# A change to a kernel

A Trainium2 kernel in Tile. Each change is traced through the code before it is run; then its result is given, and at the end why.

## The inputs

From the reference program:

~~~python
D_MODEL = 1024
BATCH = 1
SEQ = 256
DEPTH = 4
N_MIXERS = 3
N_HEADS = 16
HEAD_DIM = 64
ATTN_SCALE = HEAD_DIM ** -0.5
BLOCK = 128
NUM_BUCKETS = 32
MAX_DISTANCE = 2048
RMS_EPS = 1e-6
NEG_INF = -1e30
FORCE_SCORE = 1e9
DIL_CONFIGS = ((128, 1), (512, 4), (2048, 16))
N_DIL = len(DIL_CONFIGS)
A_IN = N_DIL * 3 * N_HEADS * HEAD_DIM
B_KV_HEADS = 2
B_WINDOW = 128
B_IN = (N_HEADS + 2 * B_KV_HEADS) * HEAD_DIM
C_KV_HEADS = 2
CMP_BLOCK = 32
CMP_STRIDE = 16
SEL_BLOCK = 64
N_SELECT = 16
C_WINDOW = 512
CMP_HIDDEN = 256
C_IN = N_HEADS * HEAD_DIM + 6 * C_KV_HEADS * HEAD_DIM + 3 * N_HEADS
D_FF = 2816
CONV_WIDTH = 3
N_A = (DEPTH + 2) // 3
N_B = (DEPTH + 1) // 3
N_C = DEPTH // 3
kernel_name = 'hybrid_dilated_sink_nsa_trunk'
_drawn_inputs = setup_inputs
def setup_inputs(seed: int = 0) -> dict:
    key = jax.random.key(seed)
    ks = jax.random.split(key, 17)
    HQ = N_HEADS * HEAD_DIM
    def nrm(k, shape, scale):
        return jax.random.normal(k, shape, jnp.float32) * scale
    return {
        'x': nrm(ks[0], (BATCH, SEQ, D_MODEL), 1.0),
        'rel_table': nrm(ks[1], (NUM_BUCKETS, N_HEADS), 0.3),
        'norm_gains': 1.0 + nrm(ks[2], (DEPTH, 4, D_MODEL), 0.05),
        'a_w_in': nrm(ks[3], (N_A, D_MODEL, A_IN), D_MODEL ** -0.5),
        'a_w_o': nrm(ks[4], (N_A, HQ, D_MODEL), HQ ** -0.5),
        'b_w_in': nrm(ks[5], (N_B, D_MODEL, B_IN), D_MODEL ** -0.5),
        'b_sinks': nrm(ks[6], (N_B, N_HEADS), 0.5),
        'b_w_o': nrm(ks[7], (N_B, HQ, D_MODEL), HQ ** -0.5),
        'c_w_in': nrm(ks[8], (N_C, D_MODEL, C_IN), D_MODEL ** -0.5),
        'c_cmp_pos': nrm(ks[9], (N_C, 2, CMP_BLOCK, HEAD_DIM), 0.1),
        'c_cmp_w1': nrm(ks[10], (N_C, 2, CMP_BLOCK * HEAD_DIM, CMP_HIDDEN), (CMP_BLOCK * HEAD_DIM) ** -0.5),
        'c_cmp_w2': nrm(ks[11], (N_C, 2, CMP_HIDDEN, HEAD_DIM), CMP_HIDDEN ** -0.5),
        'c_w_o': nrm(ks[12], (N_C, HQ, D_MODEL), HQ ** -0.5),
        'ffn_w_up': nrm(ks[13], (DEPTH, D_MODEL, 2 * D_FF), D_MODEL ** -0.5),
        'ffn_conv_w': nrm(ks[14], (DEPTH, CONV_WIDTH, 2 * D_FF), 0.5),
        'ffn_conv_b': nrm(ks[15], (DEPTH, 2 * D_FF), 0.01),
        'ffn_w_down': nrm(ks[16], (DEPTH, D_FF, D_MODEL), D_FF ** -0.5),
    }
def setup_inputs(seed=0):
    import zlib
    import numpy as np
    out = dict(_drawn_inputs(seed))
    spreads = {}
    factors = {'ffn_conv_b': 3.01}
    for name, (base, spread) in spreads.items():
        noise = np.random.default_rng([zlib.crc32(name.encode()), seed]).standard_normal(out[name].shape)
        drawn = base * np.exp(spread * noise) if base else spread * noise
        out[name] = __import__('jax').numpy.asarray(drawn.astype(out[name].dtype))
    for name, factor in factors.items():
        out[name] = (out[name] * factor).astype(out[name].dtype)
    return out
~~~

## The kernel

This version passes the check below. Parts that the changes do not touch are left out, as marked.

~~~python
import math
from contextlib import ExitStack
import numpy as np
import concourse.bass as bass
import concourse.tile as tile
from concourse import mybir
from concourse.masks import make_identity
F32 = mybir.dt.float32
F32R = mybir.dt.float32r
BF16 = mybir.dt.bfloat16
AF = mybir.ActivationFunctionType
ALU = mybir.AluOpType
AX = mybir.AxisListType
PSUM = bass.MemoryType.PSUM
DRAM = bass.MemoryType.DRAM
P = 128
D = 1024
KB = D // P
S = 256
H = 16
HD = 64
NPAIR = H // 2
DEPTH = 4
N_MIXERS = 3
D_FF = 2816
NFF = D_FF // P
NUM_BUCKETS = 32
MAX_DISTANCE = 2048
EPS = 1e-6
BIG = 1e30
DILATIONS = ((128, 1), (512, 4), (2048, 16))
ROW_B, ROW_C, NROW = 1024, 1408, 1792
SCALE = 0.125
UNIT = 1024
U = 1
EVERY = 1
HOLD = 8
AHEAD = 8
ACT_LAG = 3
RAW = 4
ROWS = [slice(0, 64), slice(64, P)]
TILES = [slice(0, P), slice(P, S)]
TURNS = [slice(0, S, 2), slice(1, S, 2)]
WBUFS = 6
TUNED = {'DUPM': 'pool', 'EVC2': '0', 'EVC3': '0', 'CS': 'gg', 'CM': '13', 'BM': '13', 'FREE': '0', 'EVB1': '0', 'EVB4': '0', 'EVC1': '0', 'EVC4': '0', 'EVF': '0', 'BS': 'gv', 'AS': 'vv', 'AEV': '3', 'TAIL': '2', 'CH1': '1', 'CR4': '0', 'CR6': '0', 'BR4': '0', 'BR6': '1', 'XF': '5', 'XA': '3', 'XB': '3', 'XC': '2', 'PFH': '1', 'WARM': '0', 'RG': 'V', 'ORD': '1', 'E1': '3', 'G1': '1', 'X1': '1', 'GATE': 'G', 'CH0': '0', 'CW0': '9', 'CW1': '9', 'PB': '6', 'PTB': '4', 'VHB': '0', 'VHC': '0', 'BPO': '4', 'CPO': '4', 'BLAG': '1', 'CLAG': '1', 'FDB': 'v', 'FDC': 'v', 'FD': 'v', 'FDL': 'v', 'QB': '5', 'VB': '3', 'PA': '8', 'BA': '2', 'AO': '0', 'AQ': '3', 'AV': '0'}
XF = int(TUNED.get("XF", "3"))
XA = int(TUNED.get("XA", "3"))
XB = int(TUNED.get("XB", "3"))
XC = int(TUNED.get("XC", "2"))
def EV(x):
    return int(TUNED.get("EV" + x, "0" if x == "F" else "1"))
BB = int(TUNED.get("BB", "4"))
FREE = int(TUNED.get("FREE", "1"))
TAIL = int(TUNED.get("TAIL", "2"))
ORD = int(TUNED.get("ORD", "1"))
GATE = TUNED.get("GATE", "D")
PB = int(TUNED.get("PB", "8"))
PTB = int(TUNED.get("PTB", "2"))
VB = int(TUNED.get("VB", "3"))
QBUFS = int(TUNED.get("QB", "6"))
def opt(name, default):
    return TUNED.get(name, default)
MIXER = [i % N_MIXERS for i in range(DEPTH)]
def unit_cols(w, cols):
    return w[:, cols].reshape(KB, P, -1).transpose(1, 0, 2).reshape(P, -1)
def tok_units(w):
    n = w.shape[1]
    k = UNIT // n
    blocks = w.reshape(KB, P, n).transpose(1, 0, 2)
    return [blocks[:, i : i + k].reshape(P, -1) for i in range(0, KB, k)]
def a_units(w_in, w_o):
    HQ = H * HD
    out = []
    def qk(hp):
        for g in range(3):
            for i in range(2):
                c0 = (g * 3 + i) * HQ + hp * P
                out.append(unit_cols(w_in, slice(c0, c0 + P)))
    def v(hp, groups):
        for g in groups:
            c0 = (g * 3 + 2) * HQ + hp * P
            both = w_in[:, c0 : c0 + 2 * P].reshape(KB, P, 2 * P).transpose(1, 0, 2)
            for half in range(2):
                out.append(both[:, 4 * half : 4 * half + 4].reshape(P, -1))
    for hp in (0, 2, 4):
        v(hp, (0,))
    for hp in range(NPAIR):
        qk(hp)
        if hp in (0, 2, 4):
            v(hp, (1, 2))
    v(NPAIR - 2, range(3))
    out += [w_o[k * P : (k + 1) * P] for k in range(KB)]
    return out
def pair_cols(r):
    return np.concatenate([np.arange(r * HD, (r + 1) * HD), np.arange((8 + r) * HD, (9 + r) * HD)])
def b_units(w_in, w_o):
    HQ = H * HD
    out = tok_units(w_in[:, np.concatenate([pair_cols(r) for r in range(4)])])
    out += tok_units(w_in[:, HQ : HQ + 2 * P])
    out += [unit_cols(w_in, pair_cols(r)) for r in range(4, NPAIR)]
    out += [w_o[pair_cols(r)] for r in range(NPAIR)]
    return out
def c_units(w_in, w1, w_o):
    HQ = H * HD
# ... lines 105 to 111 left out
    for i in range(2):
        blocks = w1[i].reshape(16, P, 256)
        for c in range(4):
            out.append(blocks[4 * c : 4 * c + 4].transpose(1, 0, 2).reshape(P, -1))
    out += [unit_cols(w_in, pair_cols(r)) for r in range(4, NPAIR)]
    out += [w_o[pair_cols(r)] for r in range(NPAIR)]
    return out
def ff_units(w_up, w_down):
    out = tok_units(np.concatenate([w_up[:, c : c + P] for c in (0, D_FF, P, D_FF + P)], 1))
    out += tok_units(np.concatenate([w_up[:, c : c + P] for c in (2 * P, D_FF + 2 * P)], 1))
    for i in range(3, NFF):
        out.append(unit_cols(w_up, slice(i * P, (i + 1) * P)))
        out.append(unit_cols(w_up, slice(D_FF + i * P, D_FF + (i + 1) * P)))
    out += [w_down[k * P : (k + 1) * P] for k in range(NFF)]
    return out
def pack_weights(t, layers):
    units = []
    for i in layers:
        j = i // N_MIXERS
        if MIXER[i] == 0:
            units += a_units(t["a_w_in"][j], t["a_w_o"][j])
        elif MIXER[i] == 1:
            units += b_units(t["b_w_in"][j], t["b_w_o"][j])
        else:
            units += c_units(t["c_w_in"][j], t["c_cmp_w1"][j], t["c_w_o"][j])
        units += ff_units(t["ffn_w_up"][i], t["ffn_w_down"][i])
    if len(units) % U:
        units.append(np.zeros_like(units[0]))
    n = len(units) // U
    packed = np.empty((n, P, U, UNIT), np.float32)
    for k, u in enumerate(units):
        packed[k // U, :, k % U] = u
    return packed.reshape(n, P, U * UNIT)
def pack_conv(conv_w, conv_b):
    both = np.concatenate([conv_w, conv_b[:, None]], 1)
    return both.reshape(DEPTH, 4, 2, NFF, P).transpose(0, 4, 3, 2, 1).reshape(DEPTH, P, NFF * 8)
def t5_bucket(d):
    max_exact = NUM_BUCKETS // 2
    df = np.maximum(d, 1).astype(np.float32)
    large = max_exact + (
        np.log(df / np.float32(max_exact)) / np.float32(math.log(MAX_DISTANCE / max_exact)) * np.float32(NUM_BUCKETS - max_exact)
    ).astype(np.int32)
    large = np.minimum(large, NUM_BUCKETS - 1)
    return np.where(d < max_exact, d, large)
# ... lines 156 to 175 left out
    slot = (np.arange(P)[:, None] // 16 == np.arange(8)[None]).astype(np.float32)
    return onehot, np.concatenate([mask_c, any_c, slot], 1).copy()
def halves(first, end):
    cut = max(first, end - 2)
    return [(k, h) for k in range(first, cut) for h in range(2)] + [(k, h) for h in range(2) for k in range(cut, end)]
class Trunk:
    def __init__(self, ctx, tc, ins, out, layers):
        self.tc, self.nc, self.ctx, self.ins, self.out, self.layers = tc, tc.nc, ctx, ins, out, layers
        nc = self.nc
        def pool(name, bufs=1, space=None):
            kw = {} if space is None else {"space": space}
            return ctx.enter_context(tc.tile_pool(name=name, bufs=bufs, **kw))
        self.const = pool("const")
        self.work = pool("work")
        self.small = pool("small", 6)
        self.wpool = pool("weights")
        self.dram = pool("scratch", 1, DRAM)
        self.psum = pool("psum", 1, PSUM)
        self.unit = 0
        self.behind = []
        self.marks = []
        self.defer = None
        self.pre = []
        self.bounds = {}
        self.att_layer = None
        self.pool_every = 0
        self.vhi = 0
    def ps_mm(self, name):
        return self.psum.tile([P, 512], F32, tag="mm", bufs=2, name=name)
    def ps_one(self, name):
        return self.psum2.tile([P, 512], F32, tag="one", bufs=2, name=name)
    def ps_big(self, name):
        return self.psum2.tile([P, 2, 512], F32, tag="big", bufs=1, name=name)
    def ps_tr(self, name):
        return self.psum.tile([P, 512], F32, tag="tr", bufs=2, name=name)
    def ps_ot(self, name):
        return self.psum.tile([P, 512], F32, tag="ot", bufs=2, name=name)
    def ps_y(self, t, name):
        if t == 1 and self.two_banks:
            y = self.ps_big(f"y1_{name}")
            return [y[:, i] for i in range(2)]
        return [(self.ps_mm, self.ps_one)[t](f"y{t}_{i}_{name}") for i in range(2)]
    def split(self, hi, lo, src, engine=None, vh=False):
        if vh:
            self.nc.vector.tensor_copy(hi, src)
        else:
            self.nc.scalar.activation(hi, src, AF.Copy)
        return (engine or self.nc.vector).tensor_tensor(lo, src, hi.bitcast(F32), op=ALU.subtract)
    def load(self, c):
        raw = self.wpool.tile([P, U * UNIT], F32, tag="raw", bufs=RAW, name=f"raw{c}")
        self.nc.sync.dma_start(raw, self.ins["weights"][c])
        return raw
    def next_unit(self, pool=None):
        if self.pre:
            return self.pre.pop(0)
        nc = self.nc
        u = self.unit
        if u in self.at_unit:
            self.at_unit.pop(u)()
        self.unit += 1
        c, j = divmod(u, U)
        self.behind = [x for x in self.behind if u < x[0] + x[2]]
        self.bounds[u] = [ins for first, others, _ in self.behind if u >= first for ins in others]
        with ExitStack() as ctx:
            for ins in self.bounds.pop(u - RAW, ()):
                if self.defer is None:
                    ctx.enter_context(self.tc.issue_after(ins))
            if j == 0:
                self.raw = self.ahead.pop(0) if self.ahead else self.load(c)
        pool, bufs = pool or (self.wpool, WBUFS)
        hi = pool.tile([P, UNIT], F32R, tag="wh", bufs=bufs, name=f"wh{u}")
        lo = pool.tile([P, UNIT], F32R, tag="wl", bufs=bufs, name=f"wl{u}")
        with ExitStack() as ctx:
            for ins in self.bounds[u]:
                if self.defer is None:
                    ctx.enter_context(self.tc.issue_after(ins))
            gp = self.pool_every and u % self.pool_every == 0
            vh = self.vhi and u % self.vhi == 0
            raw = self.raw[:, j * UNIT : (j + 1) * UNIT]
            if self.defer is not None:
                nc.scalar.activation(hi, raw, AF.Copy)
                self.defer.append(lambda: nc.vector.tensor_tensor(lo, raw, hi.bitcast(F32), op=ALU.subtract))
            else:
                self.split(hi, lo, raw, nc.gpsimd if gp else None, vh)
        return hi, lo
    def mm3(self, out, lhs, rhs, start, stop):
        lh, ll = lhs
        rh, rl = rhs
        mm = self.nc.tensor.matmul
        mm(out, lh, rh, start=start, stop=False)
        mm(out, lh, rl, start=False, stop=False)
        return mm(out, ll, rh, start=False, stop=stop)
    def setup(self):
        nc, ins = self.nc, self.ins
        self.h = [self.const.tile([P, D], F32, name=f"h{t}") for t in range(2)]
# ... lines 271 to 283 left out
        self.ident = self.const.tile([P, P], F32, name="ident")
        make_identity(nc, self.ident)
        self.neg_half = self.const.tile([P, 1], F32, name="neg_half")
        nc.gpsimd.memset(self.neg_half, -0.5)
        return gain
    def bias_setup(self):
# ... lines 290 to 292 left out
        self.rows = self.dram.tile([H, NROW], F32, name="rows")
        with self.tc.tile_pool(name="setup", bufs=1) as sp:
            onehot = sp.tile([64, NROW], F32, name="onehot")
            nc.sync.dma_start(onehot, ins["onehot"])
            table = sp.tile([64, 32], F32, name="table")
            nc.gpsimd.memset(table, 1.0)
            nc.sync.dma_start(table[:NUM_BUCKETS, :H], ins["rel_table"])
            rows = sp.tile([H, NROW], F32, name="rows_sb")
# ... lines 301 to 306 left out
    def toeplitz(self, dst, head, first, *dims):
        base = self.rows[0:1, 0:1]
        dims = dims or ([1, P], [1, dst.shape[-1]])
        src = bass.AP(base.tensor, base.offset + head * NROW + first, [list(x) for x in dims])
        self.nc.sync.dma_start(dst, src)
    def rstd(self, ms, name):
        nc = self.nc
        v = self.small.tile([P, 1], F32, tag="v", name=f"v_{name}")
        nc.vector.tensor_scalar(v, ms[:, 0:1], ms[:, 1:2], EPS, op0=ALU.add, op1=ALU.add)
        r = self.small.tile([P, 1], F32, tag="r", name=f"r_{name}")
        self.p_last = nc.gpsimd.tensor_tensor(r, v, self.neg_half, op=ALU.pow)
        return r
    def gain(self, layer, n, place, queue=None):
        pool, tag, bufs = place
        g = pool.tile([P, D], F32, tag=tag, bufs=bufs, name=f"gain{layer}_{n}")
        row = self.ins["norm_gains"][layer, n : n + 1]
        (queue or self.nc.gpsimd).dma_start(g, bass.AP(row.tensor, row.offset, [[0, P], [1, D]]))
        return g
    def square(self, ms, i, x, name):
        junk = self.work.tile([P, 512], BF16, tag="junk", bufs=1, name=f"junk_{name}_{i}")
        return self.nc.scalar.activation(junk, x, AF.Square, scale=D**-0.5, accum_out=ms[:, i : i + 1])
    def post_norm(self, t, y, g, name):
        nc = self.nc
        ms = self.small.tile([P, 2], F32, tag="ms", name=f"ms_{name}")
        z = self.work.tile([P, 2, 512], F32, tag="z", bufs=2, name=f"z_{name}")
        def gained(i):
            nc.vector.tensor_tensor(z[:, i], y[i], g[:, i * 512 : (i + 1) * 512], op=ALU.mult)
# ... lines 334 to 341 left out
    def pre_norm(self, t, g, name):
        nc = self.nc
        ms = self.small.tile([P, 2], F32, tag="ms", name=f"ms_{name}")
        for i in range(2):
            square = self.square(ms, i, self.h[t][:, i * 512 : (i + 1) * 512], name)
        z = self.work.tile([P, D], F32, tag="z", bufs=2, name=f"z_{name}")
        r = self.rstd(ms, name)
        for i in range(2):
            sl = slice(i * 512, (i + 1) * 512)
            last = nc.vector.scalar_tensor_tensor(z[:, sl], in0=self.h[t][:, sl], scalar=r, in1=g[:, sl], op0=ALU.mult, op1=ALU.mult)
        self.last = (square, last)
        return z
# ... lines 354 to 367 left out
    def new_yT(self, name):
        return [self.work.tile([P, KB, S], F32R, tag=f"yT{i}", bufs=1, name=f"yT{i}_{name}") for i in range(2)]
    def proj(self, out, yT, unit):
        hi, lo = (u.rearrange("p (k n) -> p k n", k=KB) for u in unit)
        for k in range(KB):
            last = self.mm3(out, (hi[:, k], lo[:, k]), (yT[0][:, k], yT[1][:, k]), k == 0, k == KB - 1)
        return last
    def proj_tok(self, toks, out, yT, units, nk=4):
        for u, unit in enumerate(units):
            hi, lo = (w.rearrange("p (k n) -> p k n", k=nk) for w in unit)
            for k in range(nk):
                kb = u * nk + k
                x = [y[:, kb, toks] for y in yT]
                last = self.mm3(out, x, (hi[:, k], lo[:, k]), kb == 0, kb == len(units) * nk - 1)
        return last
    def early(self, yT, outs, late, more):
        nc = self.nc
        units = [self.next_unit() for _ in range(6)]
        both = [self.ps_ot(f"early{self.unit}_{t}") for t in range(2)]
        for t in range(2):
            if t == 1:
                late()
            self.proj_tok(TILES[t], both[t], yT, units[:4], 2)
            tok = self.work.tile([P, 512], F32, tag="z", bufs=2, name=f"tok{self.unit}_{t}")
            nc.scalar.activation(tok, both[t], AF.Copy)
            last = self.proj_tok(TILES[t], more[:, t * S : (t + 1) * S], yT, units[4:])
            with self.tc.issue_after(last.ins):
                for n in range(4):
                    nc.tensor.transpose(outs[n][:, t * P : (t + 1) * P], tok[:, n * P : (n + 1) * P], self.ident)
    def turn(self, more, n, after):
        nc = self.nc
        tok = self.work.tile([P, 512], F32, tag="z", bufs=2, name=f"tok{self.unit}")
        tok = tok[:, : 2 * n * P].rearrange("p (t n) -> p t n", t=2)
        nc.scalar.activation(tok, more.rearrange("p (t n) -> p t n", t=2)[:, :, : n * P], AF.Copy)
        out = self.ps_tr(f"turn{self.unit}")
        with ExitStack() as ctx:
# ... lines 404 to 409 left out
    def rows_mm(self, y, xT, unit, half, start, stop):
        sl = slice(half * 512, half * 512 + 512)
        return self.mm3(y[half], xT, (unit[0][:, sl], unit[1][:, sl]), start, stop)
    @staticmethod
    def backwards(x):
        ap = [list(a) for a in x.ap]
        return bass.AP(x.tensor, x.offset + ap[-1][1] - 1, ap[:-1] + [[-1, ap[-1][1]]])
    def stats(self, n, name):
        return [self.small.tile([P, n], F32, tag=f"{w}{n}", bufs=6, name=f"{w}_{name}") for w in ("nm", "den")]
    def exps(self, p, s, bias, st, c, floor=BIG, n=None):
        nc = self.nc
        nm, den = (x[:, c : c + 1] for x in st)
        nc.vector.tensor_tensor_reduce(p if n is None else p[:, :n], s, self.backwards(bias), -SCALE, floor, ALU.add, ALU.min, nm)
        self.marks.append(nc.scalar.activation(p, p, AF.Exp, bias=nm, scale=-1.0, accum_out=den))
    def later(self, mark, n=1):
        self.behind.append((self.unit, [mark.ins], n))
    def scale(self, p, rden, c, more=None, how="v"):
        if how == "a":
            assert more is None
            self.nc.scalar.activation(p, p, AF.Copy, scale=rden[:, c : c + 1])
            return
        eng = self.nc.gpsimd if how == "g" else self.nc.vector
        if more is None:
            eng.tensor_scalar(p, p, rden[:, c : c + 1], None, op0=ALU.mult)
        else:
            eng.tensor_scalar(p, p, rden[:, c : c + 1], more, op0=ALU.mult, op1=ALU.mult)
    def p_transposed(self, parts, name):
        nc = self.nc
        ps = self.ps_tr(f"pT_{name}")
        for i, x in enumerate(parts):
            nc.tensor.transpose(ps[:, i * P : (i + 1) * P], x, self.ident)
        n = len(parts) * P
        pt = self.att.tile([P, 2, self.pt_cols], F32R, tag="pt", bufs=self.pt_bufs, name=f"pt_{name}")
        self.split(pt[:, 0, :n], pt[:, 1, :n], ps[:, :n])
        return pt
    def pv(self, out, v, parts, name, start, stop):
        mm = self.nc.tensor.matmul
        if not self.padded:
            pt = self.p_transposed(parts, name)
            mm(out, v[0], pt[:, :, :S], start=start, stop=False)
            mm(out[:, :, P:], v[1], pt[:, :, S:], start=False, stop=stop)
            return
        pt = self.padded_t(parts, name)
        for kt in range(2):
            sl = slice(0, S) if kt else slice(S, 2 * S)
            for i in range(2):
                mm(out[:, 0], v[kt], pt[i][:, sl], start=start and kt == 0 and i == 0, stop=stop and kt == 1 and i == 1)
    def padded_t(self, parts, name):
        ps = self.ps_tr(f"pT_{name}")
        for i, x in enumerate((parts[2], parts[0], parts[1])):
            self.nc.tensor.transpose(ps[:, i * P : (i + 1) * P], x, self.ident)
        pt = self.pts[self.n_pt % len(self.pts)]
        self.n_pt += 1
        self.split(pt[0][:, P:], pt[1][:, P:], ps[:, : 3 * P])
        return pt
    def fold(self, o, a, ps, name, how):
        nc = self.nc
        me, other = ROWS[a], ROWS[1 - a]
        if self.padded:
            tmp = self.att.tile([P, S], F32, tag="tmp", bufs=2, name=f"tmp_{name}")
# ... lines 470 to 475 left out
        tmp = self.att.tile([P, 2, S], F32, tag="tmp", bufs=int(opt("TB", "1")), name=f"tmp_{name}")
# ... lines 477 to 483 left out
    def att_begin(self, L):
# ... lines 485 to 491 left out
        self.att = self.att_ctx.enter_context(self.tc.tile_pool(name="att", bufs=1))
        self.oT = [self.att.tile([P, NPAIR, S], F32R, name=f"oT{i}") for i in range(2)]
        self.padded = MIXER[L] and opt("PAD" + "ABC"[MIXER[L]], "1") == "1"
        if self.padded:
            self.pts = [[self.att.tile([P, 2 * S], F32R, name=f"pt{n}_{i}") for i in range(2)] for n in range(self.pt_bufs)]
# ... lines 497 to 502 left out
    def p_tiles(self, shapes, name):
        return [self.att.tile([P, *x], F32, tag=f"p{i}", bufs=self.p_bufs, name=f"p{i}_{name}") for i, x in enumerate(shapes)]
    def o_done(self, hp, o, turned=False):
        out = [x[:, hp] for x in self.oT]
        if turned:
            out = [x.rearrange("p (m t) -> p t m", t=2) for x in out]
            o = o.rearrange("p (t m) -> p t m", t=2)
        self.oT_last = self.split(*out, o)
    def out_proj(self, name, more, gains=False, units=()):
        pool = self.att_ctx.enter_context(self.tc.tile_pool(name="more", bufs=1))
        if gains:
            self.prefetch(pool)
        units = list(units)
        y = [None, None]
        def fetch(n):
            while len(units) < n:
                units.append(self.next_unit((pool, more) if len(units) >= NPAIR - more else None))
        self.fetch = fetch
        def part(t, k, half):
            if y[t] is None:
                y[t] = self.ps_y(t, name)
            x = [o[:, k, t * P : (t + 1) * P] for o in self.oT]
            return self.rows_mm(y[t], x, units[k], half, k == 0, k == NPAIR - 1)
        return part, y
    def out_early(self, part, k):
        for half in range(2):
            part(0, k, half)
    def out_done(self, part, y, done, finish):
        for k in range(NPAIR - HOLD):
            for half in range(2):
                part(1, k, half)
        for k, half in halves(done, NPAIR):
            last = part(0, k, half)
        finish(0, y)
        for k, half in halves(NPAIR - HOLD, NPAIR):
            with ExitStack() as ctx:
                if k >= FREE:
                    ctx.enter_context(self.tc.issue_after(self.turned.ins if k >= NPAIR - TAIL else last.ins))
                part(1, k, half)
        finish(1, y)
        self.att_ctx.close()
    def stacked(self, ps):
        nc = self.nc
        x = self.qks[self.n_qk % len(self.qks)]
        self.n_qk += 1
        for a in range(2):
# ... lines 549 to 556 left out
    def mixer_a(self, yT, L, finish, late):
# ... lines 558 to 561 left out
        def proj_qk(hp):
            for g in range(3):
                ps = (self.ps_tr if hp == g == 0 else self.ps_mm)(f"qk{L}_{hp}_{g}")
                for i in range(2):
                    self.proj(ps[:, i * S : (i + 1) * S], yT, self.next_unit())
                qkt[hp, g] = self.stacked(ps)
        def proj_v(jobs, late=None, then=None):
            units = [[self.next_unit() for _ in range(2)] for _ in jobs]
            tiles = [(self.ps_mm, self.ps_mm, self.ps_ot if late else self.ps_mm)[i](f"v{L}_{hp}_{g}") for i, (hp, g) in enumerate(jobs)]
            if late:
                for t in range(2):
                    if t == 1:
                        late()
                    for i in range(len(jobs)):
                        self.proj_tok(TILES[t], tiles[i][:, t * S : (t + 1) * S], yT, units[i])
            for i, (hp, g) in enumerate(jobs):
                if not late:
                    for t in range(2):
                        self.proj_tok((TURNS if g else TILES)[t], tiles[i][:, t * S : (t + 1) * S], yT, units[i])
                v = att.tile([P, 8, P], F32R, tag="v" if g else "v0", bufs=VB if g else 3, name=f"vt{L}_{hp}_{g}")
                self.split(v[:, :, :HD], v[:, :, HD:], tiles[i].rearrange("p (a b) -> p a b", b=HD))
# ... lines 583 to 586 left out
        def logits(hp, a, t):
            name = f"{L}_{hp}_{a}"
            if t == 0:
                probs[hp, a] = [att.tile([P, 4, P], F32, tag="p", bufs=self.p_bufs, name=f"p{name}_{i}") for i in range(2)]
                stats[hp, a] = self.stats(2, name)
            bias = att.tile([P, 4 * P], F32, tag="bias", bufs=int(opt("BA", "3")), name=f"bias{name}_{t}")
            far = bias[:, :S].rearrange("p (g k) -> p g k", g=2)
            head = 2 * hp + a
            self.toeplitz(far, head, 0, (1, P), (S, 2), (1, P))
            self.toeplitz(bias[:, S:], head, 2 * S + t, (2, P), (1, S))
            s = self.ps_big(f"s{name}_{t}").rearrange("p a (u h k) -> p (a u) h k", u=2, h=2)
            for g in range(3):
                x = qkt[hp, g][:, a]
                if g:
                    self.mm_s(s[:, 1 + g], x[:, 0, TURNS[t]], x[:, 1:, TURNS[t]], True, True)
                else:
                    for i in range(2):
                        self.mm_s(s[:, :2, 0], x[:, 0, TURNS[t]], x[:, 1 + i], i == 0, i == 1)
            return s, bias
        def soft(hp, a, t, s, bias):
            p, (nm, den) = probs[hp, a][t], stats[hp, a]
            far = self.backwards(bias[:, :S])
            nc.vector.tensor_tensor(far, s[:, 2:, 1], far, op=ALU.add)
            mn = nm[:, t : t + 1]
            nc.vector.tensor_tensor_reduce(p, s[:, :, 0], self.backwards(bias), -SCALE, BIG, ALU.add, ALU.min, mn)
            self.marks.append(nc.scalar.activation(p, p, AF.Exp, bias=mn, scale=-1.0, accum_out=den[:, t : t + 1]))
        def scaled(hp, a):
            _, den = stats.pop((hp, a))
            nc.vector.reciprocal(den, den)
            for t in range(2):
                self.scale(probs[hp, a][t], den, t, None, opt("AS", "vv")[t])
        def attend_s(hp):
            for a in range(2):
                for t in range(2):
                    soft(hp, a, t, *logits(hp, a, t))
                scaled(hp, a)
        def near_keys(hp, a):
            p = probs[hp, a]
            return self.p_transposed([p[t][:, k] for k in range(2) for t in range(2)], f"{L}_{hp}_{a}_0")
        def near_values(hp, a, ps, pt):
            c = 2 * (hp % 2) + a
            v = [vt[hp, 0][:, 4 * k + c] for k in range(2)]
            pt = pt.rearrange("p h (k t m) -> p h k t m", k=2, t=2)
            nc.tensor.matmul(ps, v[0], pt[:, :, 0], start=True, stop=False)
            nc.tensor.matmul(ps[:, :, :, 64:], v[1], pt[:, :, 1, :, 64:], start=False, stop=False)
        def other_keys(hp, a):
            p = probs.pop((hp, a))
            return self.p_transposed([p[t][:, 2 + g] for g in range(2) for t in range(2)], f"{L}_{hp}_{a}_1")
        def other_values(hp, a, ps, pt):
            c = 2 * (hp % 2) + a
            for g in range(2):
                for t in range(2):
                    x = pt[:, :, (2 * g + t) * P : (2 * g + t + 1) * P]
                    nc.tensor.matmul(ps[:, :, t], vt[hp, 1 + g][:, 4 * t + c], x, start=False, stop=g == t == 1)
        def pv_near(hp, a, ps):
            near_values(hp, a, ps, near_keys(hp, a))
        def pv_far(hp, a, ps):
            other_values(hp, a, ps, other_keys(hp, a))
        def out_tile(hp, a):
            return self.ps_ot(f"ot{L}_{hp}_{a}").rearrange("p (h t m) -> p h t m", h=2, t=2)
        def folded(hp, ots, how):
            o = att.tile([P, S], F32, tag="o", bufs=1, name=f"o{L}_{hp}")
            for a in range(2):
                self.fold(o[ROWS[a]], a, ots[a].rearrange("p h t m -> p h (t m)"), f"{L}_{hp}_{a}", how)
            self.o_done(hp, o, True)
        def attend_pv(hp, how):
            ots = []
            for a in range(2):
                ps = out_tile(hp, a)
                pv_near(hp, a, ps)
                pv_far(hp, a, ps)
                ots.append(ps)
            folded(hp, ots, how)
# ... lines 660 to 662 left out
        qkp = qk_ctx.enter_context(self.tc.tile_pool(name="qk", bufs=1))
        self.qks = [qkp.tile([P, 2, 3, S], F32R, name=f"qk{i}") for i in range(QBUFS)]
# ... lines 665 to 670 left out
        proj_qk(0)
        for hp in range(NPAIR - 2):
            attend_s(hp)
            if hp == 0:
# ... lines 675 to 677 left out
            if hp + 1 in (2, 4):
                proj_v([(hp + 1, 1), (hp + 1, 2)])
        hp, last = NPAIR - 2, NPAIR - 1
        attend_s(hp)
        self.pool_every = int(opt("AQ", "0"))
        proj_qk(last)
        self.pool_every = 0
        units = [self.next_unit() for _ in range(4)]
        with self.tc.manual_schedule(engines={mybir.EngineType.PE, mybir.EngineType.DVE, mybir.EngineType.Activation, mybir.EngineType.Pool}):
            self.defer = []
            tiles = [self.ps_mm(f"v{L}_{hp}_{g}") for g in range(2)]
            turned = {}
            ots = {(k, a): None for k in (hp, last) for a in range(2)}
            def low(n=1):
                for _ in range(n):
                    self.defer.pop(0)()
            def v_part(g, t):
                self.proj_tok((TURNS if g else TILES)[t], tiles[g][:, t * S : (t + 1) * S], yT, units[2 * g : 2 * g + 2])
            def v_split(g):
                v = att.tile([P, 8, P], F32R, tag="v" if g else "v0", bufs=VB if g else 3, name=f"vt{L}_{hp}_{g}")
                self.split(v[:, :, :HD], v[:, :, HD:], tiles[g].rearrange("p (a b) -> p a b", b=HD))
                vt[hp, g] = vt[last, g] = v
            def near(k, a):
                ots[k, a] = out_tile(k, a)
                near_values(k, a, ots[k, a], turned.pop((k, a)))
            def other(k, a):
                other_values(k, a, ots[k, a], turned.pop((k, a)))
            def folding(k, a):
                if a == 0:
                    turned[k] = att.tile([P, S], F32, tag="o", bufs=1, name=f"o{L}_{k}")
                self.fold(turned[k][ROWS[a]], a, ots[k, a].rearrange("p h t m -> p h (t m)"), f"{L}_{k}_{a}", "v")
            units.append(self.next_unit())
            v_part(0, 0)
            soft(last, 0, 0, *logits(last, 0, 0))
            turned[hp, 0] = near_keys(hp, 0)
            low()
            units.append(self.next_unit())
            v_part(0, 1)
            x = logits(last, 0, 1)
            v_split(0)
            soft(last, 0, 1, *x)
            tiles.append(self.ps_mm(f"v{L}_{hp}_2"))
            turned[hp, 1] = near_keys(hp, 1)
            low()
            v_part(1, 0)
            soft(last, 1, 0, *logits(last, 1, 0))
            near(hp, 0)
            turned[hp, 0] = other_keys(hp, 0)
            held = [self.next_unit()]
            scaled(last, 0)
            low()
            v_part(1, 1)
            held.append(self.next_unit())
            x = logits(last, 1, 1)
            near(hp, 1)
            soft(last, 1, 1, *x)
            v_split(1)
            turned[hp, 1] = other_keys(hp, 1)
            low()
            qk_ctx.close()
            part, y = self.out_proj(f"o{L}", XA, True, held)
            v_part(2, 0)
            self.fetch(3)
            scaled(last, 1)
            low()
            self.fetch(4)
            v_part(2, 1)
            low()
            v_split(2)
            self.fetch(5)
            for k in range(3):
                part(0, k, 0)
            for a in range(2):
                other(hp, a)
                folding(hp, a)
                turned[last, a] = near_keys(last, a)
            low()
            self.fetch(6)
            for k in range(3):
                part(0, k, 1)
            near(last, 0)
            turned[last, 0] = other_keys(last, 0)
            low()
            self.fetch(7)
            self.out_early(part, 3)
            near(last, 1)
            turned[last, 1] = other_keys(last, 1)
            self.o_done(hp, turned.pop(hp), True)
            low()
            self.fetch(8)
            self.out_early(part, 4)
            other(last, 0)
            folding(last, 0)
            low()
            part(0, 5, 0)
            other(last, 1)
            folding(last, 1)
            self.o_done(last, turned.pop(last), True)
            self.pre = [self.next_unit()]
            low()
            part(0, 5, 1)
            self.out_early(part, 6)
            assert not self.defer
            self.defer = None
        self.behind.append((self.unit, [self.oT_last.ins], 4))
        self.out_done(part, y, NPAIR - 1, finish)
    def proj_pair(self, yT, r, q, then=None):
        ps = (self.ps_tr if then else self.ps_mm)(f"q{self.unit}")
        for i in range(2):
            last = self.proj(ps[:, i * S : (i + 1) * S], yT, self.next_unit())
            if then and i == 0:
                then(last)
        self.q_done(q, r, ps)
    def q_done(self, q, r, ps):
        for a in range(2):
            me, other = ROWS[a], ROWS[1 - a]
            src = ps[me].rearrange("p (r s) -> p r s", r=2)
            self.nc.scalar.activation(q[me, r : r + 2, a], src, AF.Copy)
            self.nc.vector.tensor_tensor(q[other, r : r + 2, a], src, q[me, r : r + 2, a].bitcast(F32), op=ALU.subtract)
    def k_done(self, kd, kl, ps):
        nc = self.nc
        src = ps.rearrange("p (i s) -> p i s", s=S)
        for a in range(2):
            for half in range(2):
                nc.scalar.activation(kd[ROWS[half], :, a], src[ROWS[a]], AF.Copy)
            me = ROWS[a]
            nc.vector.tensor_tensor(kl[me, :, a], src[me], kd[me, :, a].bitcast(F32), op=ALU.subtract)
    def mm_s(self, out, q, k, start, stop):
        with ExitStack() as ctx:
            if self.s_last is not None and ORD:
                ctx.enter_context(self.tc.issue_after(self.s_last.ins))
            self.s_last = self.nc.tensor.matmul(out, q, k, start=start, stop=stop)
    def qk(self, out, q, k, kl):
        self.mm_s(out, q, k, True, False)
        self.mm_s(out, q, kl, False, True)
    def ps_s(self, one, name):
        return [(self.ps_one if one else self.ps_mm)(f"s{name}_{i}") for i in range(2)]
    def early_q(self, yT, q, late, more):
        tiles = [self.ps_mm(f"q{self.unit}_{r}") for r in range(2)]
        self.early(yT, [x[:, i * S : (i + 1) * S] for x in tiles for i in range(2)], late, more)
        return tiles
    def pairs(self, yT, q, attend_s, attend_pv, L, finish, hook=None):
# ... lines 820 to 823 left out
        for r in range(NPAIR):
# ... lines 825 to 829 left out
            X = "BC"[MIXER[L] - 1]
            G = lambda k, d: int(TUNED.get(X + k, d))
# ... lines 832 to 843 left out
            if r == 1:
                self.pool_every = EV("C4" if MIXER[L] == 2 else "B4")
                self.vhi = int(TUNED.get("VH" + X, "0"))
                part, y = self.out_proj(f"o{L}", XB if MIXER[L] == 1 else XC)
            while part and self.n_out < min(NPAIR, 2 * r):
                self.later(self.marks[-1 - per])
                self.n_out += 1
                self.fetch(self.n_out)
            if r >= 1:
                attend_pv(r - 1)
            while r >= G("PO", 4) and done < r - G("LAG", 1):
                self.out_early(part, done)
                done += 1
        attend_pv(NPAIR - 1)
        self.later(self.marks[-1], 4)
        self.pool_every = self.vhi = 0
        self.out_done(part, y, done, finish)
    def mixer_b(self, yT, L, finish, late):
# ... lines 862 to 864 left out
        sink = att.tile([P, H], F32, name="sink")
        row = ins["b_sinks"][L // N_MIXERS : L // N_MIXERS + 1]
        nc.sync.dma_start(sink, bass.AP(row.tensor, row.offset, [[0, P], [1, H]]))
        nsink = att.tile([P, H], F32, name="nsink")
        nc.scalar.activation(nsink, sink, AF.Copy, scale=-1.0)
        q = att.tile([P, NPAIR, 2, S], F32R, name="q")
        more = self.ps_one(f"kv{L}")
        tiles = self.early_q(yT, q, late, more)
        self.prefetch(att)
        self.bias_setup()
        kd, kl = (att.tile([P, 1, 2, S], F32R, name=x) for x in ("kd", "kl"))
        v = att.tile([P, 2, 2, 2, P], F32R, name="v")
        probs, stats, scores, turns, outs, sums = {}, {}, {}, {}, {}, {}
        def new_p(r):
            stats[r] = self.stats(4, f"{L}_{r}")
            for a in range(2):
                p = att.tile([P, P + S + 2], F32, tag="p", bufs=self.p_bufs, name=f"p{L}_{r}_{a}")
                ends = p[:, P : P + 1]
                ends = bass.AP(ends.tensor, ends.offset, [list(ends.ap[0]), [S + 1, 2]])
                own = nsink[:, r + 8 * a : r + 8 * a + 1]
                nc.gpsimd.tensor_copy(ends, bass.AP(own.tensor, own.offset, [list(own.ap[0]), [0, 2]]))
                probs[r, a] = [p[:, : P + 1], p[:, P + 1 :]]
        def logits(r):
            ss = self.ps_s(True, f"{L}_{r}")
            for a in range(2):
                s = scores[r, a] = ss[a].rearrange("p (t k) -> p t k", t=2)
                for t in range(2):
                    nc.tensor.matmul(s[:, t], q[:, r, a, TILES[t]], kd[:, 0, a], start=True, stop=False)
                    nc.tensor.matmul(s[:, t], q[:, r, a, TILES[t]], kl[:, 0, a], start=False, stop=True)
        def soft(r, a):
            head = r + 8 * a
            bias = att.tile([P, 1, S], F32, tag="bias", bufs=BB, name=f"bias{L}_{r}_{a}")
            self.toeplitz(bias[:, 0], head, ROW_B)
            s = scores.pop((r, a))
            for t in range(2):
                n = (t + 1) * P
                self.exps(probs[r, a][t], s[:, t, :n], bias[:, 0, :n], stats[r], 2 * a + t, nsink[:, head : head + 1], n)
        def scaled(r, a):
            den = stats[r][1]
            nc.vector.reciprocal(den[:, 2 * a : 2 * a + 2], den[:, 2 * a : 2 * a + 2])
            for t in range(2):
                n = (t + 1) * P
                sc = den[:, 2 * a + t : 2 * a + t + 1]
                sc = bass.AP(sc.tensor, sc.offset, [list(sc.ap[0]), [0, n]])
                nc.gpsimd.tensor_tensor(probs[r, a][t][:, :n], probs[r, a][t][:, :n], sc, op=ALU.mult)
        def turned(r, a):
            pp = probs.pop((r, a))
            ps = turns[r, a] = self.ps_tr(f"pT{L}_{r}_{a}")
            for i, x in enumerate((pp[1][:, P:S], pp[0][:, :P], pp[1][:, :P])):
                nc.tensor.transpose(ps[:, i * P : (i + 1) * P], x, self.ident)
            outs[r, a] = self.pts[self.n_pt % len(self.pts)]
            self.n_pt += 1
            nc.scalar.activation(outs[r, a][0][:, P:], ps[:, : 3 * P], AF.Copy)
        def turned_low(r, a):
            hi, lo = outs[r, a]
            nc.vector.tensor_tensor(lo[:, P:], turns.pop((r, a))[:, : 3 * P], hi[:, P:].bitcast(F32), op=ALU.subtract)
        def values(r):
            o = sums[r] = self.ps_ot(f"ot{L}_{r}")[:, :S]
            for a in range(2):
                pt = outs.pop((r, a))
                for kt in range(2):
                    sl = slice(0, S) if kt else slice(S, 2 * S)
                    self.mm3(o, [v[:, kt, a, i] for i in range(2)], [x[:, sl] for x in pt], a == kt == 0, a == kt == 1)
        ahead = [self.next_unit() for _ in range(2)]
        part, y = self.out_proj(f"o{L}", XB)
        with self.tc.manual_schedule(engines={mybir.EngineType.PE, mybir.EngineType.DVE, mybir.EngineType.Activation, mybir.EngineType.Pool}):
            nc.scalar.activation(self.small.tile([P, 1], F32, tag="warm", bufs=1, name=f"warm{L}"), self.neg_half, AF.Exp)
# ... lines 932 to 990 left out
    def compress(self, att, ps, L, kc, vc, slot):
        nc, ins = self.nc, self.ins
        posT = att.tile([P, 2, 32], F32, name="posT")
        nc.sync.dma_start(posT, ins["cmp_pos"])
        w2 = att.tile([P, 2, 2, P], F32, name="w2")
        nc.sync.dma_start(w2, ins["cmp_w2"])
        cT = att.tile([P, 2, S + 32], F32, name="cT")
        nc.gpsimd.memset(cT[:, :, S:], 0.0)
        nc.scalar.activation(cT[:, :, :S], ps.rearrange("p (a b) -> p a b", a=2), AF.Copy)
        hid = att.tile([32, 2, 256], F32, name="hid")
        for i in range(2):
            xf = att.tile([P, 16, 2, 16], F32, tag="xf", bufs=1, name=f"xf{i}")
# ... lines 1003 to 1010 left out
            xs = [att.tile([P, 16, 32], F32R, tag=f"xs{j}", bufs=2, name=f"xs{i}_{j}") for j in range(2)]
# ... lines 1012 to 1024 left out
        hidT = att.tile([P, 2, 32], F32, name="hidT")
        if "T" in GATE: self.first = [nc.vector.tensor_copy(hidT.rearrange("p a b -> p (a b)"), ps[:, :64]), g1]
        else: self.first = [nc.scalar.activation(hidT.rearrange("p a b -> p (a b)"), ps[:, :64], AF.Copy)]
        hidV = att.tile([P, 2, 4, 32], F32, name="hidV")
# ... lines 1029 to 1048 left out
        vhl = att.tile([P, P], F32R, name="vhl")
# ... lines 1050 to 1052 left out
    def mixer_c(self, yT, L, finish, late):
# ... lines 1054 to 1056 left out
        self.cst = att.tile([P, 280], F32, name="cst")
        nc.gpsimd.dma_start(self.cst, ins["masks"])
        slot = self.cst[:, 272:280]
        kc = [att.tile([P, 2, 32], F32R, name=f"kc{i}") for i in range(2)]
        for x in kc:
            nc.gpsimd.memset(x.bitcast(F32), 0.0)
        vc = att.tile([P, 8, P], F32R, name="vc")
        q = att.tile([P, NPAIR, 2, S], F32R, name="q")
        more = self.ps_one(f"v{L}")
# ... lines 1066 to 1069 left out
        v = att.tile([P, 8, P], F32R, name="v")
# ... lines 1071 to 1078 left out
        kd, kl = (att.tile([P, 2, 2, S], F32R, name=x) for x in ("kd", "kl"))
# ... lines 1080 to 1084 left out
        gT = self.work.tile([P, D], F32, tag="z", bufs=2, name="gT")[:, :S]
# ... lines 1086 to 1089 left out
        gate = att.tile([P, 2, 3 * H], F32, name="gate")
        nc.vector.tensor_scalar(gate, ps[:, :S].rearrange("p (t n) -> p t n", t=2)[:, :, : 3 * H], 0.5, 0.5, op0=ALU.mult, op1=ALU.add)
        self.pool_every = EV("C2")
        with self.tc.tile_pool(name="cmp", bufs=1) as cp:
            self.compress(cp, cc, L, kc, vc, slot)
        flats, pcs, probs = {}, {}, {}
        def compressed(c):
            lT = self.work.tile([P, D], F32, tag="z", bufs=2, name=f"lT{c}")[:, :S]
# ... lines 1098 to 1107 left out
            n = att.tile([P, 2, 8, 16], F32, tag="nc", bufs=1, name=f"nc{c}")
# ... lines 1109 to 1111 left out
            m = self.small.tile([P, 16], F32, tag="m16", bufs=2, name=f"mc{c}")
# ... lines 1113 to 1116 left out
            den = self.small.tile([P, 16], F32, tag="d16", bufs=2, name=f"dc{c}")
# ... lines 1118 to 1128 left out
        def weights(c):
            flat = flats.pop(c)
            ps = getattr(self, "ps_" + TUNED.get("PC", "tr"))(f"pc{L}_{c}")
            for t in range(2):
                nc.tensor.transpose(ps[:, t * P : (t + 1) * P], flat[:, t * P : (t + 1) * P], self.ident)
            pc = att.tile([P, 2, S], F32R, tag="pc", bufs=2, name=f"pc{c}")
            self.split(pc[:, 0], pc[:, 1], ps[:, :S])
            pcs[c] = pc
        def attend_s(r):
            for a in range(2):
                name = f"{L}_{r}_{a}"
                head = r + 8 * a
                bias = att.tile([P, 1, S], F32, tag="bias", bufs=BB, name=f"bias{name}")
# ... lines 1142 to 1152 left out
                CS = TUNED.get("CS", "vv")
                if "g" in CS:
                    gsel = gate[:, :, H + head : H + head + 1]
                    gsel = bass.AP(gsel.tensor, gsel.offset, [list(gsel.ap[0]), [3 * H, 2], [H, 2]])
                    rg = self.small.tile([P, 4], F32, tag="rg", bufs=4, name=f"rg_{name}")
# ... lines 1158 to 1169 left out
        def attend_pv(r):
            o = att.tile([P, S], F32, tag="o", bufs=1, name=f"o{L}_{r}")
# ... lines 1172 to 1190 left out
    def ffn(self, yT, L, finish, late):
        nc = self.nc
        with self.tc.tile_pool(name="ffn", bufs=1) as fp:
            cw = fp.tile([P, NFF, 2, 4], F32, name="cw")
            nc.sync.dma_start(cw, self.ins["conv"][L])
            act = [fp.tile([P, NFF, S], F32R, name=f"act{i}") for i in range(2)]
            def activate(i, ps):
                c = fp.tile([P, 2, S], F32, tag="c", bufs=2, name=f"c{L}_{i}")
# ... lines 1199 to 1207 left out
                g = fp.tile([P, S], F32, tag="g", bufs=2, name=f"g{L}_{i}")
# ... lines 1209 to 1228 left out
            def part(t, k, unit, half):
                x = [a[:, k, t * P : (t + 1) * P] for a in act]
                return self.rows_mm(y[t], x, unit, half, k == 0, k == NFF - 1)
# ... lines 1232 to 1246 left out
    def run(self):
# ... lines 1248 to 1250 left out
        def enter(t, L, n):
            if t == 0:
                state["yT"] = self.new_yT(f"{L}_{n}")
            z = self.pre_norm(t, gains[L, n], f"pre{L}_{n}_{t}")
            if t == 0:
                self.transpose_in(0, z, state["yT"], f"{L}_{n}_0")
            return z
# ... lines 1258 to 1266 left out
        for n, L in enumerate(self.layers):
            for sub in range(2):
                yT, zs, was = state["yT"], z, name
                def late():
                    self.transpose_in(1, zs[1], yT, f"{was}_1")
                def prefetch(pool):
                    place = (pool, "gain", 2)
                    gains[L, 1 + 2 * sub] = self.gain(L, 1 + 2 * sub, place)
                    if nxt:
                        gains[nxt] = self.gain(*nxt, place)
# ... lines 1277 to 1280 left out
                def finish(t, y):
                    self.post_norm(t, y[t], gains[L, 1 + 2 * sub], f"post{L}_{sub}_{t}")
                    self.turned = None
                    if nxt:
                        z.append(enter(t, *nxt))
                        if t == 0:
                            self.behind.append((self.unit + (4 if sub else 2), [x.ins for x in self.last], AHEAD))
                    else:
                        nc.sync.dma_start(self.out[0, t * P : (t + 1) * P], self.h[t])
                self.two_banks = sub == 0 and MIXER[L] == 0
                with self.tc.tile_pool(name=f"psum{L}_{sub}", bufs=1, space=PSUM) as self.psum2:
# ... lines 1292 to 1297 left out
def trunk_kernel(tc, ins, out, layers=tuple(range(DEPTH))):
    with ExitStack() as ctx:
        Trunk(ctx, tc, ins, out, layers).run()
# ... lines 1301 to 1317 left out
def kernel(**inputs):
# ... lines 1319 to 1323 left out
    for name, a in lay_out(inputs).items():
        a = np.ascontiguousarray(a)
        arrays[f"in_{name}_dram"] = a
        aps[name] = nc.dram_tensor(f"in_{name}_dram", a.shape, mybir.dt.from_np(a.dtype), kind="ExternalInput").ap()
    out = nc.dram_tensor("out_0_dram", (1, S, D), F32, kind="ExternalOutput").ap()
# ... lines 1329 to 1333 left out
~~~

## The check

Each version is built for the chip and then run in the instruction-level simulator with its race detector on. The run must end, and the outputs must be finite and agree with the reference within bounds. A version can fail by a data race, a semaphore race, a deadlock, NaN or inf, wrong values, a read of memory that it has not written, or a refusal by the build. The simulator fills memory that was never written with NaN and refuses most reads of bytes that still belong to an earlier tile. Tile gives a tile its slot at its first write; tiles of one tag take their slots in the order in which the code first writes them, while other ready work may be reordered; a deadlock over slots is found when the kernel is built. The race detector takes semaphore waits and drains, with what follows from them, as order. Queue order serves between TensorE's matmuls and transposes, except in the row-tile case below; on another engine it does not order a compute instruction's write after an earlier compute instruction's read, whatever the distance. It also counts as data races, when nothing orders them, two engines on one PSUM bank and 32-partition quadrant, reads included; two matmuls from different row tiles of one tiling mode into one bank and quadrant; and two Pool instructions in which different Q7 cores both read or both write the same 16 partitions, the cores being counted from each operand's start partition. A wait on an engine's compute instruction covers its earlier compute instructions. Most reads of SBUF or PSUM bytes last written under another tensor's name are refused, padding included.

## Change 1, to the kernel above

~~~diff
--- before.py
+++ after.py
@@ -195,7 +195,6 @@
         self.behind = []
         self.marks = []
         self.defer = None
-        self.pre = []
         self.bounds = {}
         self.att_layer = None
         self.pool_every = 0
@@ -226,8 +225,6 @@
         self.nc.sync.dma_start(raw, self.ins["weights"][c])
         return raw
     def next_unit(self, pool=None):
-        if self.pre:
-            return self.pre.pop(0)
         nc = self.nc
         u = self.unit
         if u in self.at_unit:
@@ -512,11 +509,11 @@
         pool = self.att_ctx.enter_context(self.tc.tile_pool(name="more", bufs=1))
         if gains:
             self.prefetch(pool)
-        units = list(units)
+        units, held = list(units), bool(units)
         y = [None, None]
         def fetch(n):
             while len(units) < n:
-                units.append(self.next_unit((pool, more) if len(units) >= NPAIR - more else None))
+                units.append(self.next_unit((pool, more) if NPAIR - more <= len(units) + held < NPAIR + held else None))
         self.fetch = fetch
         def part(t, k, half):
             if y[t] is None:
@@ -709,61 +706,62 @@
             units.append(self.next_unit())
             v_part(0, 0)
             soft(last, 0, 0, *logits(last, 0, 0))
+            low()
             turned[hp, 0] = near_keys(hp, 0)
-            low()
             units.append(self.next_unit())
             v_part(0, 1)
             x = logits(last, 0, 1)
             v_split(0)
             soft(last, 0, 1, *x)
+            low()
             tiles.append(self.ps_mm(f"v{L}_{hp}_2"))
             turned[hp, 1] = near_keys(hp, 1)
-            low()
+            held = [self.next_unit()]
             v_part(1, 0)
             soft(last, 1, 0, *logits(last, 1, 0))
+            low()
             near(hp, 0)
             turned[hp, 0] = other_keys(hp, 0)
-            held = [self.next_unit()]
             scaled(last, 0)
-            low()
+            held.append(self.next_unit())
             v_part(1, 1)
-            held.append(self.next_unit())
             x = logits(last, 1, 1)
             near(hp, 1)
+            v_split(1)
             soft(last, 1, 1, *x)
-            v_split(1)
+            low()
             turned[hp, 1] = other_keys(hp, 1)
-            low()
             qk_ctx.close()
             part, y = self.out_proj(f"o{L}", XA, True, held)
+            self.fetch(3)
             v_part(2, 0)
-            self.fetch(3)
+            low()
             scaled(last, 1)
-            low()
             self.fetch(4)
             v_part(2, 1)
             low()
             v_split(2)
-            self.fetch(5)
             for k in range(3):
                 part(0, k, 0)
+            self.fetch(5)
             for a in range(2):
                 other(hp, a)
                 folding(hp, a)
                 turned[last, a] = near_keys(last, a)
-            low()
+                if a == 0:
+                    low()
             self.fetch(6)
             for k in range(3):
                 part(0, k, 1)
+            low()
             near(last, 0)
             turned[last, 0] = other_keys(last, 0)
-            low()
             self.fetch(7)
             self.out_early(part, 3)
+            low()
             near(last, 1)
             turned[last, 1] = other_keys(last, 1)
             self.o_done(hp, turned.pop(hp), True)
-            low()
             self.fetch(8)
             self.out_early(part, 4)
             other(last, 0)
@@ -773,8 +771,6 @@
             other(last, 1)
             folding(last, 1)
             self.o_done(last, turned.pop(last), True)
-            self.pre = [self.next_unit()]
-            low()
             part(0, 5, 1)
             self.out_early(part, 6)
             assert not self.defer
~~~

### Trace

1. Hunks in order.
- `__init__`: removes `self.pre`.
- `next_unit`: removes the pop from `self.pre`; every call now consumes a new weight unit.
- `out_proj`: adds a flag `held`, and changes which indices of `units` take tags `wh`/`wl` from pool "more" (`bufs` = `more`) instead of `self.wpool` (6 bufs).
- `mixer_a`, manual block: moves `low()`, `next_unit()`, `fetch` and `v_split(1)`; makes one `low()` conditional on `a == 0`; drops the last `next_unit` and one `low()`. Touched: tags `wh`, `wl`, `raw`, `v`, PSUM tag `mm`, and the list `self.defer`.

2. Does anything printed still use `self.pre`? Its readers in `next_unit` and its writer in `mixer_a` are both gone. The unit formerly taken last in the block is now taken by the first `next_unit()` of the following sublayer. The numbering stays sequential through `self.unit += 1`, so the weight order holds.

3. Do pushes and pops of `self.defer` match? Each `next_unit` in the block pushes one entry. Pushes: two `units.append`, two for `held`, then fetch(3) to fetch(8), which makes 10. Pops: after `soft(last, 0, 0)`, after `soft(last, 0, 1)`, after `soft(last, 1, 0)`, after `soft(last, 1, 1)`, after `v_part(2, 0)`, after `v_part(2, 1)`, at `a == 0`, after the half-1 parts, after `out_early(part, 3)`, and the unchanged one after `folding(last, 0)`: 10. Each push precedes its pop, so `assert not self.defer` holds.

4. Is a `lo` read before it is written? `v_part(2, 0)` needs `units[4]` and `units[5]`, lows 1 and 2. `part(0, 0..2, 0)` needs lows 3, 4, 5; low 5 comes after `v_part(2, 0)`. `out_early(part, 3)` needs low 6, `out_early(part, 4)` low 7, `part(0, 5, 0)` low 8, `out_early(part, 6)` low 9, and `part(0, 7, ..)` in `out_done` low 10. Each is emitted earlier.

5. wpool slots with `WBUFS = 6`. Four v units precede the block and two follow: six. `held[0]` takes the slot of `units[0]`, last read by `v_part(0, 1)`, emitted earlier. `held[1]` takes that of `units[1]`, same reader. Index 2 takes that of `units[2]` and index 3 that of `units[3]`, last read by `v_part(1, 1)`, also earlier. These close.

6. `v_split(1)` now precedes `soft(last, 1, 1, *x)`. It reads `tiles[1]`, finished by `v_part(1, 1)`, and its readers are the later `other` calls. `tiles[2]` is written by `v_part(2, 0)` after `v_split(0)` freed an `mm` slot. Nothing is cut.

7. Which indices does the new condition send to pool "more"? In A, `XA = 3`, so `more = 3`, and `held` is a list of two, so the flag is True. The test becomes 5 <= len + 1 < 9, that is len 4, 5, 6, 7. First trip len = 2: 3, wpool. len = 3: 4, wpool. len = 4: 5, "more". len = 7: 8 < 9, "more". Adding `held` to the upper bound too leaves it at len < 8, always true inside fetch(8). Four units thus go through tags with `bufs=3`. In B the flag is False and the test gives 5, 6, 7, which fits three.

8. Can index 7 reuse the slot of index 4 in time? Index 4 takes slot 0, 5 slot 1, 6 slot 2, and 7 needs the first one released. Index 4 is read by `out_early(part, 4)` for token tile 0, but also by `part(1, 4, half)`. With `HOLD = 8`, `range(NPAIR - HOLD)` is empty, so no tile-1 part is issued early. `out_done(part, y, NPAIR - 1, finish)` first issues `part(0, 7, 0)` and `part(0, 7, 1)`, setting `last`; only then does the loop over `halves(0, 8)` reach `part(1, 4, ..)`.

9. Could the scheduler pull `part(1, 4, ..)` forward? `FREE` is 0, so `k >= FREE` always holds, and with `TAIL = 2`, k = 4 takes `issue_after(last.ins)`. It is therefore ordered behind `part(0, 7, 1)`, whose matmuls read `wh`/`wl` of index 7. That `wh` is written by `nc.scalar.activation(hi, raw, AF.Copy)`, which waits for index 4's release, which waits for `part(1, 4, ..)`. The cycle is closed. Indices 5 and 6 have tile-1 readers at k = 5 and 6, also after `part(0, 7, ..)`, so no other slot frees sooner.

10. Remaining places: pool "more" keeps three buffers, so space there does not grow. `raw` has four buffers and at most a few deferred subtractions are outstanding. Neither adds an earlier failure.

11. Weighing: lows, wpool and PSUM rotation close; the slot cycle of `wh` in "more" holds on every schedule and in the first mixer. The forecast is that slot allocation at build time finds the deadlock, before any numbers exist.

Verdict before the run: it deadlocks (chance of passing: 3 in 100).

### Result

The version deadlocked.

~~~text
DeadlockException: Deadlock detected!
Tile wh79_3602 (needed by I-3604, InstActivation from kernel.py::253) is waiting for a slot of tag 'wh' of pool 'more' (bufs=3); all of that tag's slots are held by wh76_3511, wh77_3551, wh78_3577.
Tile raw83_3802 (needed by I-3803, InstDMACopy from kernel.py::225) is waiting for a slot of tag 'raw' of pool 'weights' (bufs=4); all of that tag's slots are held by raw79_3600, raw80_3784, raw81_3790, raw82_3796.
If the tiles on a line above must be live at the same time, raise bufs= for their tag or give some of them another tag.
  line 1325, in kernel: with _tile.TileContext(nc, schedule_with_timeline_sim=True) as tc:
~~~

## Trying a fix

Steps 7 to 9 found it: wh76, wh77 and wh78 are indices 4 to 6 holding the three slots, wh79 is index 7. On the raw83 line, raw79, one of the four holders, waits for that copy. The bound `NPAIR + held` must admit three indices; 4 to 6 keep the earlier start.

~~~diff
--- before.py
+++ after.py
@@ -514,5 +514,5 @@
         def fetch(n):
             while len(units) < n:
-                units.append(self.next_unit((pool, more) if NPAIR - more <= len(units) + held < NPAIR + held else None))
+                units.append(self.next_unit((pool, more) if NPAIR - more <= len(units) + held < NPAIR else None))
         self.fetch = fetch
         def part(t, k, half):
~~~

Indices 4, 5 and 6 fit the three slots, and index 7 goes to `wpool`, where `units[4]` and `units[5]` were last read by `v_part(2, 1)`, emitted before `fetch(8)`. Mixers B and C keep their last three and two indices. Space stays the same. The following sublayer finds one free slot, and the others return with the tile-1 parts, which need none of its units. The left-out hooks in `at_unit` remain a small risk. Chance of passing: 88 in 100.

The patched version passed the check.

The run confirms that with the bound at `< NPAIR` the build finds a slot order and the check passes; the patched version was not run on a chip. The patch cures the fault and keeps the earlier start of pool "more" at index 4. It gives up the fourth place there: index 7 holds a `weights` slot until `part(1, 7, half)`, so the following sublayer's sixth unit waits for that. The moved calls were not tested one by one.

## Why change 1 failed

A tag can hold no more live tiles than its `bufs`, and a tile that waits for a slot must not stand before the last reader of every holder where those last readers are ordered behind a reader of that tile. The rule comes from how Tile gives out slots. Before the change, `len(units) >= NPAIR - more` together with the stop of `fetch` at `NPAIR` sent at most `more` indices to the pool, whatever `more` was, and exactly three in mixer A. Adding `held` to both ends moved the start down by one and left the end open.

On a chip. The build stops while the instructions are being ordered, so no program exists and nothing reaches a chip.

The trace in hindsight. The forecast was right. Step 7 decided it, by running the condition over the indices; steps 8 and 9 hold and close the cycle. The ten pushes and ten pops of step 3 recount correctly, as do the low numbers of step 4 and the four reused slots of step 5.

The patched version passes with the moved `low()` and `next_unit()` calls in place, so under this check their new order is sound as a whole.

To carry over. When a change rewrites the condition that assigns tiles to a tagged pool, count the indices that satisfy it at both ends against `bufs`, then, where they are more, find whether the last reader of every holder is ordered behind a reader of the tile that waits.
